# A change to a kernel

A Trainium2 kernel in raw Bass. Each change is traced through the code before it is run; then its result is given, and at the end why.

## The inputs

From the reference program:

~~~python
D_MODEL = 1024
BATCH = 1
SEQ = 1024
DEPTH = 1
DEC_BATCH = 8
DEC_SEQ = 1
PAST_LEN = 4096
PAGE_SIZE = 128
N_GROUPS = 4
W_GRP = D_MODEL // N_GROUPS
HEAD_DIM = 64
H_A = W_GRP // HEAD_DIM
H_C = W_GRP // HEAD_DIM
H_M = 4
HEAD_DIM_M = W_GRP // H_M
G_B = 4
GB_DIM = W_GRP // G_B
CHUNK = 128
QBLK = 128
C_PAIRS = ((128, 1), (512, 4), (2048, 16))
C_WIN = 2048
N_MEM = 256
N_BUCKETS = 32
MAX_DIST = 2048
CONV_W = 3
D_FF = ((8 * D_MODEL // 3 + 127) // 128) * 128
FORGET_BIAS_MEAN = 2.0
EPS = 1e-6
NEG = -1e30
PROJ_WIDTHS = (W_GRP, W_GRP, W_GRP, H_A, W_GRP, W_GRP, W_GRP, W_GRP, W_GRP, W_GRP)
D_IN = sum(PROJ_WIDTHS)
kernel_name = 'hybrid_fox_sgu_dilated_mem_decoder_step'
_drawn_inputs = setup_inputs
def setup_inputs(seed: int = 0) -> dict:
    key = jax.random.key(seed)
    ks = iter(jax.random.split(key, 40))
    def nrm(shape, scale=1.0):
        return scale * jax.random.normal(next(ks), shape, jnp.float32)
    n_pages = PAST_LEN // PAGE_SIZE
    n_used = DEC_BATCH * n_pages
    n_pool = n_used + (n_used + 3) // 4
    cw = min(C_WIN, PAST_LEN)
    page_table = jax.random.permutation(next(ks), n_pool)[:n_used].reshape(DEC_BATCH, n_pages).astype(jnp.int32)
    return {
        'x_prompt': nrm((BATCH, SEQ, D_MODEL)),
        'x_sample': nrm((DEC_BATCH, DEC_SEQ, D_MODEL)),
        'mem_prompt': nrm((BATCH, N_MEM, D_MODEL)),
        'cache_a_k': nrm((DEPTH, n_pool, PAGE_SIZE, H_A, HEAD_DIM)),
        'cache_a_v': nrm((DEPTH, n_pool, PAGE_SIZE, H_A, HEAD_DIM)),
        'cache_a_logf': jax.nn.log_sigmoid(FORGET_BIAS_MEAN + nrm((DEPTH, n_pool, PAGE_SIZE, H_A))),
        'cache_c_k': nrm((DEPTH, DEC_BATCH, cw, H_C, HEAD_DIM)),
        'cache_c_v': nrm((DEPTH, DEC_BATCH, cw, H_C, HEAD_DIM)),
        'cache_mem_k': nrm((DEPTH, DEC_BATCH, N_MEM, H_M, HEAD_DIM_M)),
        'cache_mem_v': nrm((DEPTH, DEC_BATCH, N_MEM, H_M, HEAD_DIM_M)),
        'state_ffn_conv': nrm((DEPTH, DEC_BATCH, CONV_W - 1, 2 * D_FF)),
        'page_table': page_table,
        'norm_mix': 1.0 + nrm((DEPTH, D_MODEL), 0.02),
        'w_in': nrm((DEPTH, D_MODEL, D_IN), D_MODEL ** -0.5),
        'b_forget': FORGET_BIAS_MEAN + nrm((DEPTH, H_A), 0.5),
        'qk_gain': 1.0 + nrm((DEPTH, 6, HEAD_DIM), 0.02),
        'w_spatial': nrm((DEPTH, G_B, CHUNK, CHUNK), CHUNK ** -0.5),
        'b_spatial': 1.0 + nrm((DEPTH, G_B, CHUNK), 0.1),
        'rel_bias': nrm((N_BUCKETS, H_C), 0.1),
        'norm_mem': 1.0 + nrm((DEPTH, D_MODEL), 0.02),
        'w_mem_kv': nrm((DEPTH, D_MODEL, 2 * W_GRP), D_MODEL ** -0.5),
        'norm_out': 1.0 + nrm((DEPTH, D_MODEL), 0.02),
        'w_out': nrm((DEPTH, D_MODEL, D_MODEL), D_MODEL ** -0.5),
        'norm_ffn': 1.0 + nrm((DEPTH, D_MODEL), 0.02),
        'w_up': nrm((DEPTH, D_MODEL, 2 * D_FF), D_MODEL ** -0.5),
        'conv_w': nrm((DEPTH, CONV_W, 2 * D_FF), CONV_W ** -0.5),
        'conv_b': nrm((DEPTH, 2 * D_FF), 0.02),
        'w_down': nrm((DEPTH, D_FF, D_MODEL), D_FF ** -0.5),
    }
def setup_inputs(seed=0):
    import zlib
    import numpy as np
    out = dict(_drawn_inputs(seed))
    spreads = {}
    factors = {'norm_mix': 2.825,
     'norm_mem': 2.837,
     'norm_out': 3.573,
     'norm_ffn': 2.936,
     'conv_b': 5.106}
    for name, (base, spread) in spreads.items():
        noise = np.random.default_rng([zlib.crc32(name.encode()), seed]).standard_normal(out[name].shape)
        drawn = base * np.exp(spread * noise) if base else spread * noise
        out[name] = jnp.asarray(drawn.astype(out[name].dtype))
    for name, factor in factors.items():
        out[name] = (out[name] * factor).astype(out[name].dtype)
    return out
~~~

## The kernel

This version passes the check below. Parts that the changes do not touch are left out, as marked.

~~~python
import math
import numpy as np
import concourse.bass as bass
from concourse import mybir
from concourse.alu_op_type import AluOpType as ALU
from contextlib import ExitStack
P = 128
DM, SEQ, NSAMP, NMEM = 1024, 1024, 8, 256
COLS = NSAMP + SEQ
KC = DM // P
NT = SEQ // P
WG, HD, NH = 256, 64, 4
DFF = 2816
FT = DFF // P
NGRP = FT // 2
# ... lines 16 to 71 left out
def build(nc, t):
# ... lines 73 to 77 left out
    with ctx:
# ... lines 79 to 144 left out
        rc, o2 = at("rc", [P, 2, 2], f32, o2)
# ... lines 146 to 168 left out
        qb, o = at("qb", [P, 8, WG], f32, o)
# ... lines 170 to 190 left out
        uhi, o6 = at("uhi", [P, 2, KC, 256], f32r, o6); ulo, o6 = at("ulo", [P, 2, KC, 256], f32r, o6)
# ... lines 192 to 194 left out
        fst, o6 = at("fst", [P, 2, DM], f32, o6)
        ahi, o6 = at("ahi", [P, 2, 2, COLS], f32r, o6); alo, o6 = at("alo", [P, 2, 2, COLS], f32r, o6)
        assert o6 <= x2off, (o6, x2off)
        ps = ctx.enter_context(nc.psum_tensor("ps", [P, 8, 512], f32))
# ... lines 199 to 219 left out
        def S(name):
            if name not in sems:
                sems[name] = ctx.enter_context(nc.semaphore(name))
            return sems[name]
# ... lines 224 to 243 left out
        def xwhere(i):
            c0, w = ((516, NMEM), (0, 516), (516, 516))[i // 8]
            return slice(c0, c0 + w), w, i % 8, 1 if i < 8 else 0
# ... lines 247 to 293 left out
        def load_pages(sp, pool, seq, group, slot, pages=range(4), dst=ring, sem="ring_ld"):
# ... lines 295 to 298 left out
        def ck_rows(cache, c, b0):
            if c == 0:
                v = cache[0, b0:b0 + 4, 1920:2048]
            elif c == 1:
# ... lines 303 to 390 left out
        def _(sp):
# ... lines 392 to 417 left out
            def outputs(k):
# ... lines 419 to 421 left out
                r = slice(tt * P, (tt + 1) * P)
# ... lines 423 to 452 left out
            for u, k in enumerate(units):
# ... lines 454 to 475 left out
                if k == (0, 4):
# ... lines 477 to 479 left out
                    sp.dma_start(qb[:, :, :], bass.AP(scr_qs.tensor, scr_qs[0].offset, [[0, P], [1, 8 * WG]]))\
# ... lines 481 to 515 left out
            for g in range(STEPS):
# ... lines 517 to 540 left out
                if g == 33:
                    sp.wait_ge(S("k_used"), NKA)
                    sp.wait_ge(S("qs_dram"), 48)
                    sp.dma_start(qb[:, :, :], bass.AP(scr_qs.tensor, scr_qs[1].offset, [[0, P], [1, 8 * WG]])).then_inc(S("qb_ld"), 16)
                if g - 1 in CMK_AT and CMK_AT[g - 1] + 4 < NCM:
                    k_load(NKA + 4 + CMK_AT[g - 1])
                if g == 46:
                    sp.wait_ge(S("k_used"), NKA + 6)
                    sp.dma_start(qb[:, :, :], bass.AP(scr_qs.tensor, scr_qs[2].offset, [[0, P], [1, 8 * WG]])).then_inc(S("qb_ld"), 16)
# ... lines 550 to 567 left out
            for h in range(NH):
                c = slice(h * HD, (h + 1) * HD)
# ... lines 570 to 585 left out
            for d in range(2, KC):
                if d >= 4:
                    sp.wait_ge(S("wo_split"), d - 1)
                    sp.dma_start(wost[d % 2][:, :, :], t["w_outL"][DORD[d]]).then_inc(S(f"wo_ld{d % 2}"), 16)
                if d < 6:
                    sp.dma_start(fst0[:, d - 2], upL[0, (d - 2) // 2, d % 2]).then_inc(S("f0_ld"), 16)
            sp.wait_ge(S("wo_split"), KC)
            def f_piece(i, src):
                sp.dma_start(fst[:, i % 2], src).then_inc(S(f"f_ld{i % 2}"), 16)
            for p in range(4, 8):
                if p >= 6:
                    sp.wait_ge(S("f_split"), p - 1)
# ... lines 598 to 611 stand in the diff
            for d in range(KC - 1):
                sp.wait_ge(S("f_free"), 4 + 12 * (NGRP - 1) + d + 1)
                sp.dma_start(t["o_yT"][:, d, :], x2[:, d, :]).then_inc(S("out"), 16)
            for ch in range(3):
                sp.wait_ge(S("last_add"), ch + 1)
                cs = slice(ch * CH, (ch + 1) * CH)
                sp.dma_start(t["o_yT"][:, KC - 1, cs], x2[:, KC - 1, cs]).then_inc(S("out"), 16)
            sp.wait_ge(S("out"), 16 * (1 + 1 + 1 + KC - 1 + 3))
        class PassTargets:
            def __init__(self, eng):
                self.eng, self.cur = eng, {}
            def wait(self, name, c):
                if c > self.cur.get(name, 0):
                    self.cur[name] = c
                    self.eng.wait_ge(S(name), c)
# ... lines 627 to 646 left out
        OPART = (slice(0, NSAMP + 3 * P), slice(NSAMP + 3 * P, NSAMP + 6 * P), slice(NSAMP + 6 * P, COLS))
# ... lines 648 to 652 left out
        def _(pe):
# ... lines 654 to 685 left out
            def page_sums():
                pe.wait_ge(S("lsuf"), 1)
                pe.wait_ge(S("lft_cp"), 2)
                for i in range(2):
                    v = slice(i * 512, (i + 1) * 512)
# ... lines 691 to 721 left out
            for u, k in enumerate(units):
# ... lines 723 to 735 left out
                elif bank[k] in (2, 3):
                    pe.wait_ge(S("rtab"), 4)
                c0 = 0 if tt == "S" else (516 + tt * P if b == 5 else NSAMP + tt * P)
                for kc in range(KC):
# ... lines 740 to 754 left out
                    elif kc == KC - 1:
# ... lines 756 to 927 left out
            def product(par, lhs_hi, lhs_lo, rhs_hi, rhs_lo, nk, before=None):
                for n in range(nk):
# ... lines 930 to 933 left out
                    for ch in range(3):
                        out = ps[:, 3 * par + ch, 0:CH]
                        cs = slice(ch * CH, (ch + 1) * CH)
# ... lines 937 to 971 left out
            for n, kc in enumerate(DORD):
                for ch in range(3):
                    out = ps[:, 3 + ch, 0:CH]
                    cs = slice(ch * CH, (ch + 1) * CH)
# ... lines 976 to 988 left out
            def up(k, before=None):
                half, j = k % 2, k // 2
                return product(k % 2, lambda kc: uhi[:, half, kc, j * P:(j + 1) * P],
                               lambda kc: ulo[:, half, kc, j * P:(j + 1) * P],
                               lambda kc: hhi[:, kc, :], lambda kc: hlo[:, kc, :], KC, before)
            def down(d, gp):
                return product(d % 2, lambda f: dhi[:, f, d * P:(d + 1) * P], lambda f: dlo[:, f, d * P:(d + 1) * P],
                               lambda f: ahi[:, gp, f, :], lambda f: alo[:, gp, f, :], 2)
            for k in range(4):
                pe.wait_ge(S("f_split"), 4)
                if k == 0:
                    pe.wait_ge(S("x2_add"), 7)
                elif k == 1:
                    pe.wait_ge(S("x2_add"), 8)
                else:
                    pe.wait_ge(S("f_free"), k - 1)
# ... lines 1005 to 1020 stand in the diff
                product(d % 2, lambda f: dlast_hi[:, f, d * P:(d + 1) * P], lambda f: dlast_lo[:, f, d * P:(d + 1) * P],
                        lambda f: ahi[:, 0, f, :], lambda f: alo[:, 0, f, :], 2).then_inc(S("f_pe"), 1)
            d = slice((KC - 1) * P, KC * P)
            pe.wait_ge(S("f_free"), 4 + 12 * (NGRP - 1) + KC - 2)
            for ch in range(3):
                out, cs = ps[:, 3 + ch, 0:CH], slice(ch * CH, (ch + 1) * CH)
                for f in range(2):
                    pe.matmul(out, dlast_hi[:, f, d], ahi[:, 0, f, cs], start=(f == 0), stop=False)
                    pe.matmul(out, dlast_hi[:, f, d], alo[:, 0, f, cs], start=False, stop=False)
                    m = pe.matmul(out, dlast_lo[:, f, d], ahi[:, 0, f, cs], start=False, stop=(f == 1))
                m.then_inc(S("last_pe"), 1)
        def ffn_waits(e, G):
            def w(name, base, per):
                e.wait_ge(S(name), base + per * (G - 1) if G else base - min(per, 4))
            return w
        @block.scalar
        def _(act):
            def split_hi(q):
# ... lines 1039 to 1042 left out
                act.activation(whi[:, q % NW, 0:w], wst[:, q % 4, 0:w], ACT.Copy).then_inc(S("w_hi"), 1)
            def x_hi(i):
# ... lines 1045 to 1048 left out
                act.activation(hhi[:, kc, c], xslot(i), ACT.Copy, scale=gain[:, g, kc:kc + 1]).then_inc(S("x_hi"), 1)
# ... lines 1050 to 1074 left out
            def second_half():
                for i in range(2 * KC, 3 * KC):
                    x_hi(i)
                    x_square(i)
                    if i in (19, 20):
                        act.wait_ge(S("lft_pe"), 4 * (i - 18))
                        act.activation(lft[:, i - 19].rearrange("p h c -> p (h c)"), ps[:, 4 + i - 19, :], ACT.Copy)\
                            .then_inc(S("lft_cp"), 1)
                act.wait_ge(S("lsuf"), 1)
            def bias_copies():
                act.wait_ge(S("rdram"), 32)
                for i in range(2):
                    act.wait_ge(S("lft_pe"), 8 + i + 1)
                    for b4 in range(4):
                        v = ps[:, 4 + i, :].rearrange("p (h b g) -> p b g h", h=NH, b=4)[:, b4]
                        m = act.activation(biasA[:, 4 * i + b4], v, ACT.Copy)
                    m.then_inc(S("lft_cp"), 1)
            for u, k in enumerate(units):
# ... lines 1093 to 1103 left out
                if b in COPY or b == 2:
                    if tt != "S":
                        wait_zo_free(act, k)
                    elif b == 1:
                        act.wait_ge(S("zs_norm"), 1)
                if b in COPY:
# ... lines 1110 to 1112 left out
                    m = act.activation(dst[:, c0:c0 + w], z[:, c0:c0 + w], ACT.Copy, scale=rx)
                if b == 2:
                    m = act.activation(dst[:, 0:512], z[:, :], ACT.Gelu_apprx_tanh, scale=rx)
                if b in NORM:
# ... lines 1117 to 1119 left out
                    m = act.activation(sq[0:r, NI[k] % 2, 0:nh * HD], z[:, c0:c0 + nh * HD], ACT.Square, scale=rx)
# ... lines 1121 to 1131 left out
                if k == (2, 4):
                    act.wait_ge(S("csum_pe"), 2)
                    act.activation(crow[:, 0, :], ps[0:32, 7, 64:64 + P], ACT.Copy).then_inc(S("crow"), 1)
                    act.activation(crow[:, 2, :], ones[0:32, :], ACT.Copy, scale=0.0).then_inc(S("crow"), 1)
# ... lines 1136 to 1139 left out
            def hi(H, piece):
                T_.wait("p_tp", PN[(H, piece)])
                i, p = int(piece[1]), H % 2
                if not two(H):
                    for a in range(2):
                        r0 = a * HD
                        if piece[0] == "q":
                            m = act.activation((q1c if i else qhl)[0:HD, p, a * 512:(a + 1) * 512], ps[r0:r0 + HD, 3, 0:512], ACT.Copy,
                                               scale=gcol(H, r0))
                        else:
                            c, z = slice(a * NMEM, (a + 1) * NMEM), ps[r0:r0 + HD, 3, 0:NMEM]
                            act.activation(khh[HD:P, p, c], z, ACT.Copy)
                            m = act.activation(khh[0:HD, p, c], z, ACT.Copy)
                    m.then_inc(S("p_hi"), 1)
                    return
                c, r0 = slice(i * 512, i * 512 + 512), p * HD
                if piece[0] == "q":
                    z = ps[r0:r0 + HD, 3 if H else FIRST[piece], 0:512]
                    act.activation(qhl[0:HD, p, c], z, ACT.Copy, scale=gcol(H, r0))
                    m = act.activation(q1c[0:HD, p, c], z, ACT.Copy, scale=gcol(H, r0))
                else:
                    z = ps[r0:r0 + HD, 3 if H else FIRST[piece], 0:512]
                    act.activation(khh[HD:P, p, c], z, ACT.Copy)
                    m = act.activation(khh[0:HD, p, c], z, ACT.Copy)
                m.then_inc(S("p_hi"), 1)
            def ex(g):
# ... lines 1166 to 1169 left out
                if two(g // NT):
                    m = act.activation(lg[:, g % 2, 0:W], lg[:, g % 2, 0:W], ACT.Exp, scale=-1.0, bias=nm[:, g % 2, 0:1])
                else:
                    for a in range(2):
                        c = slice(a * NMEM, (a + 1) * NMEM)
                        m = act.activation(lg[:, g % 2, c], SBANK(g % 2)[:, c], ACT.Exp, bias=nm[:, g % 2, 1 + a:2 + a])
                m.then_inc(S("s_exp"), 1)
            def eva(g):
# ... lines 1178 to 1180 left out
                act.activation(pts[:, g % 2, 0:nb, :].rearrange("p b c -> p (b c)"), ps[:, 4, 0:nb * P],
                               ACT.Copy).then_inc(S("s_eva"), 1)
            def set_copy(n, k):
# ... lines 1184 to 1186 left out
                act.activation(mkd[:, n, :], ps[:, 7, 0:WG], ACT.Copy).then_inc(S("acc_cp"), 1)
# ... lines 1188 to 1205 left out
            def w_out_hi(d):
# ... lines 1207 to 1209 left out
                act.activation(wohi[:, d % 2], wost[d % 2][:, :, :], ACT.Copy).then_inc(S("wo_hi"), 1)
            def turn_hi(x):
                r = NSAMP if XT[x] == "S" else P
                act.wait_ge(S("ot_pe"), x + 1)
                act.activation(ocols(hhi, x), OBANK(x, r), ACT.Copy).then_inc(S("o_hi"), 1)
# ... lines 1215 to 1274 left out
            def up_hi(i, src):
                half, q4 = i // 2, i % 2
                act.activation(uhi[:, half, 4 * q4:4 * q4 + 4, :].rearrange("p k c -> p (k c)"), src, ACT.Copy)\
                    .then_inc(S("f_hi"), 1)
# ... lines 1279 to 1290 left out
            for n, kc in enumerate(DORD):
# ... lines 1292 to 1294 left out
                act.activation(hhi[:, kc, :], x2[:, kc, :], ACT.Copy, scale=gain[:, 3, kc:kc + 1]).then_inc(S("h2_hi"), 1)
# ... lines 1296 to 1299 left out
            act.activation(rstd_bc[:, 0:NSAMP], ps[:, 6, 0:NSAMP], ACT.Sqrt, scale=1.0 / DM, bias=epsc[:, 0:1])                .then_inc(S("ms_cp"), 1)
            act.activation(rstd_bc[:, 520:COLS], ps[:, 7, :], ACT.Sqrt, scale=1.0 / DM, bias=epsc[:, 0:1]).then_inc(S("ms_cp"), 1)
            act.wait_ge(S("ms_pe"), 2)
            act.activation(rstd_bc[:, NSAMP:520], ps[:, 6, :], ACT.Sqrt, scale=1.0 / DM, bias=epsc[:, 0:1]).then_inc(S("ms_cp"), 1)
            def chain_affine(w, k, ft):
                cb = convA if k % 2 == 0 else convG
                w("f_free", 4 + k + 1, 12)
                act.activation(cb[:, NSAMP:COLS], uu[:, NSAMP:COLS], ACT.Identity, scale=conv[:, 2, ft],
# ... lines 1308 to 1311 left out
            def chain_hi(w, j, gp, first=False):
# ... lines 1313 to 1315 left out
                act.activation(ahi[:, gp, j, :], convA[:, :], ACT.Copy).then_inc(S("a_hi"), 1)
            def fts(G, half, j):
                return slice(half * FT + 2 * G + j, half * FT + 2 * G + j + 1)
            def group(w, G, gp, downs, ups):
                first = G == 0
                for k in range(4):
                    if downs and k < 2:
                        w(f"f_ld{k}", 16 * 3, 48)
                        w("f_pe", 4, 12)
                        act.activation(dhi[:, k, :], fst[:, k], ACT.Copy).then_inc(S("f_hi"), 1)
                    if k == 2:
                        chain_silu(w, 0)
                        chain_hi(w, 0, gp, first)
                    chain_affine(w, k, fts(G, k % 2, k // 2))
                    if first and k >= 2:
                        for i in (2 * k - 4, 2 * k - 3):
                            act.wait_ge(S(f"f_ld{i % 2}"), 16 * (1 + i // 2))
                            act.wait_ge(S("f_pe"), k + 1)
                            up_hi(i, fst[:, i % 2])
                chain_silu(w, 1)
                chain_hi(w, 1, gp, first)
                if ups:
                    for i in range(4):
# ... lines 1339 to 1344 stand in the diff
                group(ffn_waits(act, G), G, G % 2, True, True)
            wl = ffn_waits(act, NGRP - 1)
            group(wl, NGRP - 1, 0, True, False)
            for k in range(2):
                act.wait_ge(S(f"f_ld{k}"), 16 * (3 + 3 * (NGRP - 2) + 1))
                act.wait_ge(S("f_pe"), 4 + 12 * (NGRP - 2) + 4)
                act.activation(dlast_hi[:, k, :], fst[:, k], ACT.Copy).then_inc(S("f_hi"), 1)
        @block.vector
        def _(dve):
            chain = [0]
            def link(ins):
                chain[0] += 1
                ins.then_inc(S("dve_chain"), 1)
                dve.wait_ge(S("dve_chain"), chain[0])
# ... lines 1359 to 1364 left out
            def tables():
                for s in (0, 2, 4):
                    link(dve.tensor_scalar(gq[:, s, :], gq[:, s, :], QSCALE, None, ALU.mult))
                dve.wait_ge(S("tab_ld"), 48)
                for j in range(3):
                    w = min(512, NR - 512 * j)
                    dve.wait_ge(S("rt_pe"), (1, 2, 6)[j])
                    dve.tensor_tensor(rtab[:, 512 * j:512 * j + w], ps[0:NH, (2, 3, 5)[j], 0:w], rtab[:, 512 * j:512 * j + w],
                                      ALU.add).then_inc(S("rtab"), 1)
                for c in range(3):
                    n = CROWS[c]
                    m = dve.tensor_scalar(bsamp[0:n, c, :], ps[0:n, 5, 256 + NH * c:256 + NH * c + NH],
                                          cv("lm")[0:n, c:c + 1], None, ALU.add)
# ... lines 1378 to 1390 left out
            def x_lo(i):
                dve.wait_ge(S("x_hi"), i + 1)
                c, w, kc, g = xwhere(i)
                dve.scalar_tensor_tensor(out=hlo[:, kc, c], in0=xslot(i), scalar=gain[:, g, kc:kc + 1],
                                         in1=hhi[:, kc, c].bitcast(f32), op0=ALU.mult, op1=ALU.subtract)\
# ... lines 1396 to 1404 left out
            tables()
            def second_half():
                stat_copy(1)
                for i in range(2 * KC, 3 * KC):
                    x_lo(i)
                dve.wait_ge(S("lft_cp"), 2)
                dve.wait_ge(S("dve_set"), 5)
                dve.wait_ge(S("rdram"), 32)
                flat = lft[:, :, :, :].rearrange("p i h c -> p (i h c)")
                link(dve.tensor_tensor_scan(lscan[:, :], lmask[:, :], flat, 0.0, ALU.mult, ALU.add))
                sc = lscan[:, :].rearrange("p (s g) -> p s g", g=PAGES)
                dve.tensor_tensor(lmask[:, :].rearrange("p (s g) -> p s g", g=PAGES),
# ... lines 1417 to 1425 stand in the diff
                dve.tensor_reduce(out=out, in_=kv.rearrange("p g (h e) -> p (g h) e", e=HD), axis=AX.X, op=ALU.add)\
                    .then_inc(S("k_used"), 1)
            def reduce_sq(k):
                c0, nh, g0 = NORM[k[0]]
                r, i = rows(k), NI[k]
                dve.wait_ge(S("act_z"), UI[k] + 1)
                if i >= 2:
                    dve.wait_ge(S("rs_norm"), i - 1)
                dve.tensor_reduce(out=ssn[0:r, i % 2, 0:nh], in_=sq[0:r, i % 2, 0:nh * HD].rearrange("p (h e) -> p h e", e=HD),
                                  axis=AX.X, op=ALU.add).then_inc(S("ss_dve"), 1)
            def finish_norm(k):
                c0, nh, g0 = NORM[k[0]]
# ... lines 1438 to 1445 left out
                dve.scalar_tensor_tensor(out=dst.rearrange("p (h e) -> p h e", e=HD), in0=z, scalar=rsx[0:r, xi(k):xi(k) + 1],
                                         in1=rsn[0:r, i % 2, 0:nh].unsqueeze(2).broadcast_to([r, nh, HD]),
                                         op0=ALU.mult, op1=ALU.mult).then_inc(S("dve_z"), 1)
                dve.wait_ge(S("dve_z"), DI[k] + 1)
                gained = [a for a in range(nh // NH) if k[1] == "S" or g0 + a in (1, 3, 5)]
                for a in gained:
                    w = dst[:, a * WG:(a + 1) * WG].rearrange("p (h e) -> p h e", e=HD)
                    m = dve.tensor_tensor(w, w, gq[0:r, g0 + a:g0 + a + 1, :].broadcast_to([r, NH, HD]), ALU.mult)
# ... lines 1454 to 1460 left out
            def forget(k):
# ... lines 1462 to 1468 left out
                dve.scalar_tensor_tensor(out=out, in0=zview(k)[:, WG:WG + NH], scalar=rsx[0:r, xi(k):xi(k) + 1],
                                         in1=pv("bf", r), op0=ALU.mult, op1=ALU.add).then_inc(S("dve_z"), 1)
            def gate(tt):
# ... lines 1472 to 1475 left out
                for g in range(NH):
                    c = slice(g * HD, (g + 1) * HD)
                    m = dve.scalar_tensor_tensor(out=ob[:, tt % 2, c], in0=ps[:, 4 + tt % 2, c],
                                                 scalar=pv("bs")[:, g:g + 1], in1=zo[:, prompt_no[k] % 4, c],
                                                 op0=ALU.add, op1=ALU.mult)
# ... lines 1481 to 1485 left out
            def new_key(g):
# ... lines 1487 to 1489 left out
                link(dve.tensor_tensor(prod8[:, 0, :], zs[:, qo:qo + WG], zs[:, ko:ko + WG], ALU.mult))
                link(dve.tensor_reduce(out=sn, in_=prod8[:, 0, :].rearrange("p (h e) -> p h e", e=HD), axis=AX.X,
                                       op=ALU.add))
                if g == 0:
                    link(dve.tensor_tensor(sn, sn, lf[0:8, 32:36], ALU.subtract))
                else:
                    link(dve.scalar_tensor_tensor(out=sn, in0=pv("rb0", 8), scalar=float(np.float32(math.log(3.0))),
                                                  in1=sn, op0=ALU.add, op1=ALU.add))
                d = small[0:8, g, 96:128].rearrange("p (b h) -> p b h", b=8)
                link(dve.tensor_tensor(d, sn.unsqueeze(1).broadcast_to([8, 8, NH]),
                                       cv("dm", 8).rearrange("p (b h) -> p b h", b=8), ALU.add))
            def maxima(g, lo_, hi_):
                c = slice(NH * lo_, NH * hi_)
# ... lines 1503 to 1508 left out
            def column_max(i):
# ... lines 1510 to 1512 left out
                dve.tensor_scalar(mxb[0:b - a, :], ones[0:b - a, :], mx[0:b - a], None, ALU.mult).then_inc(S("mx"), 1)
# ... lines 1514 to 1517 left out
            def subtract_a(half):
                T_.wait("gmax", half + 1)
                mb = small[:, 0, 64:96].rearrange("p (b h) -> p b h", b=8)
                for b in range(4 * half, 4 * half + 4):
                    i = dve.tensor_tensor(sA[:, b], sA[:, b], mb[:, b:b + 1, :].broadcast_to([P, PAGES, NH]), ALU.subtract)
                i.then_inc(S("sub"), 1)
            def subtract_cm(g):
# ... lines 1525 to 1529 left out
                dve.tensor_tensor(v, v, m.unsqueeze(1).broadcast_to([P, nc_, 32]), ALU.subtract).then_inc(S("sub"), 1)
            def new_weight(g):
                t3 = small[0:8, g, 96:128]
                link(dve.tensor_tensor(t3, small[0:8, g, 64:96], cv("e8", 8), ALU.mult))
                link(dve.tensor_reduce(out=small[0:8, g, 132:136], in_=t3.rearrange("p (b h) -> p h b", b=8), axis=AX.X,
                                       op=ALU.add))
                dve.tensor_tensor(small[0:8, g, 136:140], small[0:8, g, 128:132], small[0:8, g, 132:136], ALU.subtract)\
                    .then_inc(S("en_sub"), 1)
            def key_sums(g):
                T_.wait("e_act", 2 if g == 0 else g + 2)
                dve.tensor_reduce(out=small[:, g, 32:64].rearrange("p (b h) -> p b h", b=8), in_=gview(g), axis=AX.X,
                                  op=ALU.add).then_inc(S("esum"), 1)
            def forget_bias(half):
# ... lines 1543 to 1545 left out
                link(dve.tensor_tensor(v, v, biasA[:, 4 * half:4 * half + 4].rearrange("p b g h -> p (b g h)"), ALU.add))
            def early_softmax():
                forget_bias(0)
                new_key(0)
                maxima(0, 0, 4)
            T_ = PassTargets(dve)
            pending = None
            for u, k in enumerate(units):
                b, tt = k
                for q in CT[u]:
                    split_lo(q)
                grans = list(K_AT[u])
                def granule(n):
# ... lines 1559 to 1565 stand in the diff
                if u == 0:
                    dve.wait_ge(S("rs_row"), 1)
                if pending:
                    finish_norm(pending)
                    pending = None
                for n in grans:
                    granule(n)
                if k == (0, "S"):
                    second_half()
                if k == (0, 3):
                    stat_copy(2)
                    dve.wait_ge(S("rs_row"), 3)
# ... lines 1578 to 1583 left out
                if k == (1, NT - 1):
                    dve.wait_ge(S("dve_z"), DI[k] + 1)
                    dve.scalar_tensor_tensor(out=fb[:, :], in0=fa[:, :], scalar=-1.0, in1=fa[:, :], op0=ALU.mult,
                                             op1=ALU.min).then_inc(S("forget"), 1)
                if k == (2, "S"):
# ... lines 1589 to 1592 left out
                    dve.tensor_tensor_scan(npre[:, :], cv("rs"), lf[:, 0:32], 0.0, ALU.mult, ALU.subtract)\
# ... lines 1594 to 1612 left out
            def lo(H, piece):
                T_.wait("p_hi", PN[(H, piece)])
                i, p = int(piece[1]), H % 2
                if not two(H):
                    for a in range(2):
                        r0 = a * HD
                        if piece[0] == "q":
                            q_, c = q1c if i else qhl, slice(a * 512, (a + 1) * 512)
                            m = dve.scalar_tensor_tensor(out=q_[HD:P, p, c], in0=ps[r0:r0 + HD, 3, 0:512], scalar=gcol(H, r0),
                                                         in1=q_[0:HD, p, c].bitcast(f32), op0=ALU.mult, op1=ALU.subtract)
                        else:
                            c = slice(a * NMEM, (a + 1) * NMEM)
# ... lines 1625 to 1628 left out
                c, r0 = slice(i * 512, i * 512 + 512), p * HD
                if piece[0] == "q":
                    m = dve.scalar_tensor_tensor(out=qhl[HD:P, p, c], in0=ps[r0:r0 + HD, 3 if H else FIRST[piece], 0:512],
                                                 scalar=gcol(H, r0), in1=qhl[0:HD, p, c].bitcast(f32),
                                                 op0=ALU.mult, op1=ALU.subtract)
# ... lines 1634 to 1651 left out
            def score(g):
# ... lines 1653 to 1656 left out
                if two(H):
# ... lines 1658 to 1666 left out
                    dve.tensor_tensor_reduce(out=lg[:, g % 2, 0:W], in0=SBANK(g % 2)[:, 0:W], in1=bias_, scale=-1.0,
                                             scalar=3.0e38, op0=ALU.add, op1=ALU.min, accum_out=nm[:, g % 2, 0:1])\
                        .then_inc(S("s_nm"), 1)
                else:
                    T_.wait("s_exp", g - 1)
                    dve.tensor_reduce(out=nm[:, g % 2, 1:3], in_=SBANK(g % 2)[:, 0:W].rearrange("p (a c) -> p a c", a=2), axis=AX.X,
                                      op=ALU.max, negate=True).then_inc(S("s_nm"), 1)
            def evb(g):
                nb = nblk(g)
                if nb > 4:
                    T_.wait("s_tpb", big_to[g + 1])
                    T_.wait("s_pv", g - 1)
                    dve.tensor_copy(pts[:, g % 2, 4:nb, :].rearrange("p b c -> p (b c)"),
                                    ps[:, 5, 0:(nb - 4) * P]).then_inc(S("s_evb"), 1)
            def out(g):
                grp, hh = HEADS[g // NT]
# ... lines 1683 to 1696 stand in the diff
                grp, c, b0 = cm[i]
                nk = CROWS[c] if grp == DIL else P
                kv = ring[0:nk, i % 4]
                T_.wait("qb_ld", 32 if grp == DIL else 48)
                T_.wait(f"ring_ld{i % 4}", k_total(NKA + i))
                link(dve.tensor_tensor(kv, kv, qb[0:nk, b0:b0 + 4, :], ALU.mult))
                dst = (sC if grp == DIL else sM)[0:nk, c, b0:b0 + 4, :]
                dve.tensor_reduce(out=dst, in_=kv.rearrange("p b (h e) -> p (b h) e", e=HD), axis=AX.X, op=ALU.add)\
                    .then_inc(S("k_used"), 1)
            def dil_bias():
                T_.wait("k_used", NKA + 6)
                for c in range(3):
                    nk = CROWS[c]
                    m = dve.tensor_tensor(sC[0:nk, c], sC[0:nk, c], bsamp[0:nk, c:c + 1, :].broadcast_to([nk, 8, NH]),
                                          ALU.add)
                link(m)
            def w_out(d):
                dve.wait_ge(S(f"wo_ld{d % 2}"), 16 * (d // 2 + 1))
                g = gain[:, 2, :].unsqueeze(2).broadcast_to([P, KC, P])
                dve.tensor_tensor(wost[d % 2][:, :, :], wost[d % 2][:, :, :], g, ALU.mult).then_inc(S("wo_gain"), 1)
# ... lines 1717 to 1720 left out
            def scale_early(tt):
                T_.wait("rs_o", 2)
                dve.tensor_scalar(oN[:, tt, 0:WG], oN[:, tt, 0:WG], rso[:, tt:tt + 1], None, ALU.mult)
                v = oN[:, tt, 2 * WG:4 * WG].rearrange("p (g c) -> p g c", g=2)
                dve.tensor_tensor(v, v, rso[:, 8 + tt:24 + tt:8].unsqueeze(2).broadcast_to([P, 2, WG]), ALU.mult)
            def scale_last(x):
                tt = XT[x]
                T_.wait("rs_o", 3 if x < 2 else 4 if x < 5 else 5)
                dve.tensor_scalar(oN[:, tt, WG:2 * WG], oN[:, tt, WG:2 * WG], rso[:, 24 + tt:25 + tt], None, ALU.mult)\
# ... lines 1730 to 1733 left out
            def bc(ap):
                return ap.unsqueeze(2).broadcast_to([8, NH, HD])
            def sample_gate():
                link(dve.tensor_tensor(by_head(prod8[:, 1, :]), by_head(v_), bc(pv("w00", 8)), ALU.mult))
                link(dve.tensor_tensor(by_head(prod8[:, 1, :]), by_head(prod8[:, 1, :]), bc(pv("b0", 8)), ALU.add))
                dve.tensor_tensor(oS[:, 2, :], prod8[:, 1, :], u_, ALU.mult).then_inc(S("oS"), 1)
                dve.wait_ge(S("oS"), 1)
            def sample_out(g):
                dve.wait_ge(S("acc_ld"), 16 * 12)
                if g == 0:
                    link(dve.tensor_tensor(acc8[:, 0:2], acc8[:, 0:2], acc8[:, 2:4], ALU.add))
                    link(dve.tensor_tensor(acc8[:, 0], acc8[:, 0], acc8[:, 1], ALU.add))
# ... lines 1746 to 1751 left out
                if g < 2:
                    link(dve.tensor_tensor(dd, den, en, ALU.add))
                    link(dve.reciprocal(rd, dd))
                    link(dve.tensor_tensor(by_head(prod8[:, 0, :]), by_head(vv), bc(en), ALU.mult))
                    link(dve.tensor_tensor(prod8[:, 0, :], prod8[:, 0, :], acc, ALU.add))
                    dve.tensor_tensor(by_head(oS[:, pos, :]), by_head(prod8[:, 0, :]), bc(rd), ALU.mult)\
                        .then_inc(S("oS"), 1)
                    dve.wait_ge(S("oS"), g + 2)
                else:
                    link(dve.reciprocal(rd, den))
                    dve.tensor_tensor(by_head(oS[:, pos, :]), by_head(acc), bc(rd), ALU.mult).then_inc(S("oS"), 1)
# ... lines 1763 to 1766 left out
            for g in range(STEPS + 3):
                H, s = divmod(g, NT)
                if 0 <= g - 2 < STEPS:
                    evb(g - 2)
                if g < STEPS:
                    score(g)
                piece = prep_piece(*divmod(g - 1, NT)) if g else None
                if piece:
                    lo((g - 1) // NT + 1, piece)
                if g in K_STEP:
                    n = K_STEP[g]
                    T_.wait(f"ring_ld{n % 4}", k_total(n))
# ... lines 1779 to 1785 stand in the diff
                if g in TURN_MAX:
                    column_max(TURN_MAX[g])
                if g in SEND_MAX:
                    max_copy(SEND_MAX[g])
                if g == 2:
                    subtract_a(0)
                if g == 32:
                    forget_bias(1)
                    maxima(0, 4, 8)
                if g == 35:
                    subtract_a(1)
                    new_weight(0)
# ... lines 1798 to 1851 left out
            dve.tensor_tensor(oS[:, :, :], oS[:, :, :], rso[0:8, 32:36].unsqueeze(2).broadcast_to([8, 4, WG]), ALU.mult)\
                .then_inc(S("o_scaled"), 1)
            turn_lo(8)
            def add_x(d):
# ... lines 1856 to 1861 left out
                if d < 2:
                    for ch, cs in enumerate(OPART):
                        m = dve.tensor_tensor(x2[:, e, cs], ps[:, 3 * d + ch, 0:cs.stop - cs.start], x2[:, e, cs], ALU.add)
                else:
                    m = dve.tensor_tensor(c3(x2[:, e, :]), U3(d % 2), c3(x2[:, e, :]), ALU.add)
                m.then_inc(S("x2_add"), 1)
            def up_lo(i, src):
                half, q4 = i // 2, i % 2
                v = (slice(None), half, slice(4 * q4, 4 * q4 + 4))
                dve.tensor_tensor(ulo[v].rearrange("p k c -> p (k c)"), src,
                                  uhi[v].rearrange("p k c -> p (k c)").bitcast(f32), ALU.subtract).then_inc(S("f_split"), 1)
            def add_sq(d):
# ... lines 1874 to 1876 left out
                else:
                    dve.wait_ge(S("sacc"), d)
                    dve.tensor_tensor(sacc[:, :], sacc[:, :], sqx[:, :], ALU.add).then_inc(S("sacc"), 1)
            for d in range(KC):
# ... lines 1881 to 1888 left out
                if d >= 4:
                    dve.wait_ge(S("f_hi"), d - 3)
                    up_lo(d - 4, fst0[:, d - 4])
            for n, kc in enumerate(DORD):
# ... lines 1893 to 1895 left out
                dve.scalar_tensor_tensor(out=hlo[:, kc, :], in0=x2[:, kc, :], scalar=gain[:, 3, kc:kc + 1],
                                         in1=hhi[:, kc, :].bitcast(f32), op0=ALU.mult, op1=ALU.subtract)\
                    .then_inc(S("h2_split"), 1)
            add_sq(KC - 1)
            def bt(a):
                return a.unsqueeze(2).broadcast_to([P, 2 * FT, NSAMP])
            tmp = u10[:, :, 10:18]
            dve.wait_ge(S("x2_ldb"), 80)
            link(dve.tensor_tensor(sbase[:, :, :], stT[:, :, 0, :], bt(conv[:, 0, :]), ALU.mult))
            link(dve.tensor_tensor(tmp, stT[:, :, 1, :], bt(conv[:, 1, :]), ALU.mult))
            link(dve.tensor_tensor(sbase[:, :, :], sbase[:, :, :], tmp, ALU.add))
            link(dve.tensor_tensor(sbase[:, :, :], sbase[:, :, :], bt(conv[:, 3, :]), ALU.add))
            link(dve.tensor_copy(u10[:, :, 10:18], stT[:, :, 1, :]))
            dve.wait_ge(S("ms_cp"), 3)
            link(dve.reciprocal(rstd_bc[:, :], rstd_bc[:, :]))
            def fts(G, half, j):
                return slice(half * FT + 2 * G + j, half * FT + 2 * G + j + 1)
            def unit(w, G, k, ft, between=None):
                cb = convA if k % 2 == 0 else convG
                if k > 0 or G > 0:
                    w("tap2", 4 + k, 4)
                w("f_pe", 4 + k + 1, 12)
                dve.tensor_tensor(c3(uu[:, :]), U3(k % 2), c3(rstd_bc[:, :]), ALU.mult).then_inc(S("f_free"), 1)
                w("f_free", 4 + k + 1, 12)
                dve.tensor_copy(u10[:, ft, 0:2], uu[:, COLS - 2:COLS].unsqueeze(1))
                dve.tensor_copy(u10[:, ft, 2:10], uu[:, 0:NSAMP].unsqueeze(1))
                dve.scalar_tensor_tensor(out=cb[:, 0:NSAMP], in0=uu[:, 0:NSAMP], scalar=conv[:, 2, ft],
                                         in1=sbase[:, ft, :].rearrange("p o b -> p (o b)"), op0=ALU.mult, op1=ALU.add)\
# ... lines 1924 to 1929 left out
                dve.scalar_tensor_tensor(out=pc, in0=uu[:, NSAMP - 1:COLS - 1], scalar=conv[:, 1, ft], in1=pc,
                                         op0=ALU.mult, op1=ALU.add).then_inc(S("tap1"), 1)
# ... lines 1932 to 1934 left out
                dve.scalar_tensor_tensor(out=pc, in0=uu[:, NSAMP - 2:COLS - 2], scalar=conv[:, 0, ft], in1=pc,
                                         op0=ALU.mult, op1=ALU.add).then_inc(S("tap2"), 1)
            def gated(w, j, gp, between=None):
                w("silu", 2 + j + 1, 2)
                w("tap2", 4 + 2 * j + 2, 4)
                dve.tensor_tensor(convA[:, :], convA[:, :], convG[:, :], ALU.mult).then_inc(S("cmul"), 1)
# ... lines 1941 to 1946 left out
            def add_down(w, d, G=None):
                w("f_pe", 8 + d + 1, 12)
                dve.tensor_tensor(c3(x2[:, d, :]), U3(d % 2), c3(x2[:, d, :]), ALU.add).then_inc(S("f_free"), 1)
            def last_down_lo(k):
                dve.wait_ge(S("f_hi"), 8 + 6 * (NGRP - 2) + 2 + k + 1)
                dve.tensor_tensor(dlast_lo[:, k, :], fst[:, k], dlast_hi[:, k, :].bitcast(f32), ALU.subtract)\
                    .then_inc(S("f_split"), 1)
            def group(w, G, gp, downs, ups):
                G0 = G == 0
                for k in range(4):
                    if downs and k < 2:
                        w("f_hi", 8 + k + 1, 6)
                        dve.tensor_tensor(dlo[:, k, :], fst[:, k], dhi[:, k, :].bitcast(f32), ALU.subtract)\
                            .then_inc(S("f_split"), 1)
                    if k == 2:
                        gated(w, 0, gp)
                    unit(w, G, k, fts(G, k % 2, k // 2), (lambda: add_down(w, 0)) if downs and k == 3 else None)
                    if G0 and k >= 2:
                        for i in (2 * k - 4, 2 * k - 3):
                            dve.wait_ge(S("f_hi"), 4 + i + 1)
                            up_lo(i, fst[:, i % 2])
                if downs:
                    add_down(w, 1)
                gated(w, 1, gp, (lambda: add_down(w, 2)) if downs else None)
                if downs:
# ... lines 1972 to 1979 stand in the diff
            group(w0, 0, 0, False, False)
            for G in range(1, NGRP - 1):
                group(ffn_waits(dve, G), G, G % 2, True, True)
            group(ffn_waits(dve, NGRP - 1), NGRP - 1, 0, True, False)
            for d in range(KC - 1):
                dve.wait_ge(S("f_pe"), 4 + 12 * (NGRP - 1) + d + 1)
                dve.tensor_tensor(c3(x2[:, d, :]), U3(d % 2), c3(x2[:, d, :]), ALU.add).then_inc(S("f_free"), 1)
            for ch in range(3):
                dve.wait_ge(S("last_pe"), ch + 1)
                cs = slice(ch * CH, (ch + 1) * CH)
                dve.tensor_tensor(x2[:, KC - 1, cs], ps[:, 3 + ch, 0:CH], x2[:, KC - 1, cs], ALU.add).then_inc(S("last_add"), 1)
        @block.gpsimd
        def _(pool):
            pool.memset(nhalf[:, :], -0.5).then_inc(S("pool_chain"), 1)
            chain = [1]
            def inverse_rms(out, src, width, done, value):
                r = src.shape[0]
                n = src.shape[1]
                pool.tensor_scalar(out, src, 1.0 / width, EPS, ALU.mult, ALU.add).then_inc(S("pool_chain"), 1)
                chain[0] += 1
                pool.wait_ge(S("pool_chain"), chain[0])
                pool.tensor_tensor(out, out, nhalf[0:r, 0:n], ALU.pow).then_inc(S(done), 1)
            def x_add(i):
# ... lines 2003 to 2009 left out
                pool.tensor_tensor(sacx[:, c], sacx[:, c], (sqt0 if i % 2 else sqt1)[:, 0:w], ALU.add).then_inc(S("x_acc"), 1)
# ... lines 2011 to 2051 left out
            pool.wait_ge(S("q_ones"), 1)
            pool.memset(q1c[HD:HD + 2, 1, :].bitcast(f32), 1.0).then_inc(S("q_ones"), 1)
            pool.wait_ge(S("q_ones"), 2)
            for k in range(NV):
                if k == 54:
                    pool.wait_ge(S("o_sq"), 16)
                    inverse_rms(rso[:, 0:16], sso[:, 0:16], WG, "rs_o", 1)
                if k == 62:
                    pool.wait_ge(S("o_sq"), 24)
                    inverse_rms(rso[:, 16:24], sso[:, 16:24], WG, "rs_o", 2)
                v_load(k)
            for n, a, b in ((26, 6, 8), (29, 3, 6), (32, 0, 3)):
                pool.wait_ge(S("o_sq"), n)
# ... lines 2065 to 2070 stand in the diff
           conv_w, conv_b, w_down):
    import concourse.bacc as bacc
    from concourse.bass_utils import run_bass_kernel_spmd as run
    a = lambda x: np.asarray(x)
    xp, xs, mem = a(x_prompt)[0], a(x_sample)[:, 0], a(mem_prompt)[0]
    fmaj = lambda x: x.T.reshape(KC, P, -1).transpose(1, 0, 2)
    vec = lambda v: a(v).reshape(-1, P).T
    order = [0, 1, 4, 5, 2, 3, 6, 7]
    state = a(state_ffn_conv)[0].reshape(NSAMP, 2, 2 * FT, P).transpose(3, 2, 1, 0)
    wide = lambda v: np.broadcast_to(a(v).reshape(1, -1), (P, a(v).size))
    cw, cb = a(conv_w)[0], a(conv_b)[0]
    prm = np.concatenate([
        vec(cw[0]), vec(cw[1]), vec(cw[2]), vec(cb),
# ... lines 2084 to 2086 left out
    wu = a(w_up)[0].reshape(2, 4, P, 2, NGRP, 256)
    arrays = {
# ... lines 2089 to 2095 left out
        "w_upL": wu.transpose(4, 3, 0, 2, 1, 5).reshape(NGRP, 2, 2, P, 4 * 256),
# ... lines 2097 to 2123 left out
~~~

## The check

Each version is built for the chip and then run in the instruction-level simulator with its race detector on. The run must end, and the outputs must be finite and agree with the reference within bounds. A version can fail by a data race, a semaphore race, a deadlock, NaN or inf, wrong values, a read of memory that it has not written, or a refusal by the build. The simulator fills memory that was never written with NaN and refuses most reads of bytes that still belong to an earlier tile.

## Change 1, to the kernel above

~~~diff
--- before.py
+++ after.py
@@ -598,14 +598,25 @@
                 f_piece(p, upL[p // 4, (p % 4) // 2, p % 2])
             for G in range(1, NGRP - 1):
                 for i in range(6):
-                    sp.wait_ge(S("f_split"), G * 6 + (i + 1))
+                    if i < 2:
+                        if G > 1:
+                            sp.wait_ge(S("u_lo"), 16 * (4 * (G - 2) + 3 + i))
+                        else:
+                            sp.wait_ge(S("f_split"), 7 + i)
+                    elif i < 4:
+                        sp.wait_ge(S("f_split"), 8 + 2 * (G - 1) + i - 1)
+                    else:
+                        sp.wait_ge(S("u_lo"), 16 * (4 * (G - 1) + i - 3))
                     if i < 2:
                         f_piece(i, dnL[G * 2 + (i - 2)])
                     else:
                         f_piece(i, upL[G + 1, (i - 2) // 2, i % 2])
             for i in range(4):
+                if i < 2:
+                    sp.wait_ge(S("u_lo"), 16 * (4 * (NGRP - 3) + 3 + i))
+                else:
+                    sp.wait_ge(S("f_split"), 8 + 2 * (NGRP - 2) + i - 1)
                 p = 8 + 6 * (NGRP - 2) + i
-                sp.wait_ge(S("f_split"), p - 1)
                 f_piece(p, dnL[2 * (NGRP - 2) + i])
             sp.wait_ge(S("a_split"), 2 * NGRP)
             sp.dma_start(t["o_u10"], u10[:, :, :]).then_inc(S("out"), 16)
@@ -1005,16 +1016,18 @@
                 up(k, h2_ready if k == 0 else None).then_inc(S("f_pe"), 1)
             for G in range(1, NGRP):
                 for k in range(4):
-                    if k < 2:
-                        pe.wait_ge(S("f_split"), 6 * G + 2 * k)
+                    if k < 2 and G == 1:
+                        pe.wait_ge(S("f_split"), 6 + 2 * k)
+                    elif k < 2:
+                        pe.wait_ge(S("u_lo"), 16 * (4 * (G - 2) + 2 * (k + 1)))
                     pe.wait_ge(S("f_free"), 12 * (G - 1) + 3 + k)
                     up(k).then_inc(S("f_pe"), 1)
-                pe.wait_ge(S("f_split"), 6 * G + 4)
+                pe.wait_ge(S("f_split"), 8 + 2 * G)
                 pe.wait_ge(S("a_split"), 2 * G)
                 for d in range(KC):
                     pe.wait_ge(S("f_free"), 12 * (G - 1) + 7 + d)
                     down(d, 1 - G % 2).then_inc(S("f_pe"), 1)
-            pe.wait_ge(S("f_split"), 6 * NGRP)
+            pe.wait_ge(S("f_split"), 8 + 2 * (NGRP - 2) + 4)
             pe.wait_ge(S("a_split"), 2 * NGRP)
             for d in range(KC - 1):
                 pe.wait_ge(S("f_free"), 4 + 12 * (NGRP - 1) + d - 1)
@@ -1339,6 +1352,9 @@
                         w(f"f_ld{i % 2}", 16 * (4 + i // 2), 48)
                         w("f_pe", 7 + i // 2, 12)
                         up_hi(i, fst[:, i % 2])
+                        v = (slice(None), i // 2, slice(4 * (i % 2), 4 * (i % 2) + 4))
+                        act.activation(ulo[v].rearrange("p k c -> p (k c)"), uhi[v].rearrange("p k c -> p (k c)").bitcast(f32),
+                                       ACT.Copy, scale=-1.0).then_inc(S("u_neg"), 1)
             w0 = ffn_waits(act, 0)
             group(w0, 0, 0, False, False)
             for G in range(1, NGRP - 1):
@@ -1417,9 +1433,12 @@
                                   sc[:, :, PAGES - 1:PAGES].broadcast_to([P, 2 * NH * P // PAGES, PAGES]), sc, ALU.subtract)\
                     .then_inc(S("lsuf"), 1)
                 dve.wait_ge(S("rs_row"), 2)
+            multiplied = {}
             def k_mul(n):
                 kv = ring[:, n % 4]
-                dve.tensor_tensor(kv, kv, qb[:, n // 8:n // 8 + 1, :].broadcast_to([P, 4, WG]), ALU.mult).then_inc(S("k_mul"), 1)
+                dve.tensor_tensor(kv, kv, qb[:, n // 8:n // 8 + 1, :].broadcast_to([P, 4, WG]), ALU.mult).then_inc(S("dve_chain"), 1)
+                chain[0] += 1
+                multiplied[n] = chain[0]
             def k_sum(n):
                 kv = ring[:, n % 4]
                 out = sA[:, n // 8, 4 * (n % 8):4 * (n % 8) + 4, :]
@@ -1559,7 +1578,7 @@
                     dve.wait_ge(S("qb_ld"), 16)
                     dve.wait_ge(S(f"ring_ld{n % 4}"), k_total(n))
                     k_mul(n)
-                    dve.wait_ge(S("k_mul"), n + 1)
+                    dve.wait_ge(S("dve_chain"), multiplied[n])
                     k_sum(n)
                 if grans:
                     granule(grans.pop(0))
@@ -1683,14 +1702,16 @@
                 T_.wait("s_pv", g + 1)
                 col = OCOL[grp] + hh * HD
                 if two(g // NT):
-                    dve.reciprocal(rc[:, g % 2, 0:1], ps[:, 6, HD:HD + 1]).then_inc(S("s_rc"), 1)
-                    T_.wait("s_rc", g + 1)
+                    dve.reciprocal(rc[:, g % 2, 0:1], ps[:, 6, HD:HD + 1]).then_inc(S("dve_chain"), 1)
+                    chain[0] += 1
+                    T_.wait("dve_chain", chain[0])
                     dve.tensor_scalar(oN[:, qtile(g), col:col + HD], ps[:, 6, 0:HD], rc[:, g % 2, 0:1],
                                       None, ALU.mult).then_inc(S("s_o"), 1)
                 else:
                     z = ps[:, 6, 0:2 * (HD + 1)].rearrange("p (a e) -> p a e", a=2)
-                    dve.reciprocal(rc[:, g % 2, :].unsqueeze(2), z[:, :, HD:HD + 1]).then_inc(S("s_rc"), 1)
-                    T_.wait("s_rc", g + 1)
+                    dve.reciprocal(rc[:, g % 2, :].unsqueeze(2), z[:, :, HD:HD + 1]).then_inc(S("dve_chain"), 1)
+                    chain[0] += 1
+                    T_.wait("dve_chain", chain[0])
                     dve.tensor_tensor(oN[:, qtile(g), col:col + 2 * HD].rearrange("p (a e) -> p a e", a=2), z[:, :, 0:HD],
                                       rc[:, g % 2, :].unsqueeze(2).broadcast_to([P, 2, HD]), ALU.mult).then_inc(S("s_o"), 1)
             def cm_dot(i):
@@ -1779,7 +1800,7 @@
                     k_mul(n)
                 if g - 1 in K_STEP:
                     n = K_STEP[g - 1]
-                    T_.wait("k_mul", n + 1)
+                    T_.wait("dve_chain", multiplied[n])
                     k_sum(n)
                 if g >= 3:
                     out(g - 3)
@@ -1972,8 +1993,7 @@
                     for d in range(3, KC):
                         add_down(w, d)
                         if ups and d < KC - 1:
-                            w("f_hi", 10 + d - 2, 6)
-                            up_lo(d - 3, fst[:, (d - 3) % 2])
+                            pass
                         elif not ups and d in (3, 4):
                             last_down_lo(d - 3)
             w0 = ffn_waits(dve, 0)
@@ -2065,6 +2085,11 @@
                 inverse_rms(rso[:, 24 + a:24 + b], sso[:, 24 + a:24 + b], WG, "rs_o", n)
             pool.wait_ge(S("o_sq"), 36)
             inverse_rms(rso[0:8, 32:36], sso[0:8, 32:36], WG, "rs_o", 4)
+            for n in range(4 * (NGRP - 2)):
+                v = (slice(None), n % 4 // 2, slice(4 * (n % 2), 4 * (n % 2) + 4))
+                pool.wait_ge(S("u_neg"), n + 1)
+                pool.dma_start(ulo[v].rearrange("p k c -> p (k c)"), fst[:, n % 2], accum_op=ALU.add).then_inc(S("u_lo"), 16)
+                pool.wait_ge(S("u_lo"), 16 * (n + 1))
 def kernel(x_prompt, x_sample, mem_prompt, cache_a_k, cache_a_v, cache_a_logf, cache_c_k, cache_c_v,
            cache_mem_k, cache_mem_v, state_ffn_conv, page_table, norm_mix, w_in, b_forget, qk_gain,
            w_spatial, b_spatial, rel_bias, norm_mem, w_mem_kv, norm_out, w_out, norm_ffn, w_up,
~~~

### Trace

1. The diff, hunk by hunk.
- SP: the waits before `f_piece` use `u_lo` or new `f_split` counts; buffer `fst`, two slots.
- PE: the waits before `up` and `down` take `u_lo` and rebased `f_split`; `uhi`, `ulo`, `dhi`, `dlo`.
- ACT: after each `up_hi` in the `ups` loop, a second activation writes `ulo[v]` from `uhi[v]` with scale -1.0 and increments `u_neg`.
- DVE `k_mul`: increments `dve_chain` and records `multiplied[n]`; the granule and `K_STEP` waits follow. `out(g)`: the reciprocal uses `dve_chain` instead of `s_rc`.
- DVE group: `up_lo` is removed for groups 1 to 9.
- Pool: 36 accumulating DMAs add `fst` onto `ulo` and increment `u_lo` by 16.

2. Counts of `f_split`. NGRP = 11. The initial four `up_lo` give 4 and group 0 gives 4 more, making 8. Each group G from 1 to 10 now adds only its two `dlo`, so after the `dlo` of group G the count is 8 + 2G. PE waits for `8 + 2 * G` before `down`: 10 at G = 1, 18 at G = 5, 28 at G = 10. The two `last_down_lo` bring 30, and the final wait is 8 + 18 + 4 = 30. These agree.

3. Does SP overwrite an `fst` slot too early?
- G = 1, i = 0, 1: waits `f_split` 7 and 8, the splits of pieces 2 and 3 in group 0. Right.
- G = 1, i = 2, 3: waits 9 and 10, the two `dlo`. Right.
- G = 1, i = 4, 5: waits `u_lo` 16 and 32, the DMAs that read up pieces 0 and 1. Right.
- G = 5, i = 0: waits 16 * 15; group 4 owns DMAs 13 to 16, and number 15 read slot 0. Right.
- The tail: i = 0, 1 wait 16 * 35 and 16 * 36, the last two of the 36 DMAs; i = 2, 3 wait 27 and 28, the `dlo` of group 10.
ACT's own reads of `fst` precede `u_neg` on its in-order queue, and the DMA waits for `u_neg`. The slot accounting is sound.

4. Does PE read `ulo` before it is complete? At G = 1 the waits are `f_split` 6 and 8, the two halves from group 0. At G = 2, k = 0 waits 32 and k = 1 waits 64: two pieces of half 0, then two of half 1. At G = 10, k = 1 waits 16 * 36 = 576, which is the total. For k = 2, 3 the halves have been awaited already. These counts close too.

5. May ACT write `ulo` while PE still reads the old contents? The preceding `w("f_pe", 7 + i // 2, 12)` gives 7 for half 0 and 8 for half 1 at G = 1. The ups of G = 1 are `f_pe` 5 to 8, half 0 being numbers 5 and 7. All readers of that half are finished, for `ulo` as for `uhi`. The previous DMA into the same piece was awaited by PE before those ups, so it is ordered as well.

6. Pool DMAs. Index n maps to half `n % 4 // 2`, quarter `n % 2` and slot `n % 2`, the same as i. Each waits for `u_neg` n + 1 and then for its own full `u_lo`, so no two accumulates are in flight on one semaphore. The Trainium skill's DMA page ties accumulate and casts to GpSimd's software path, and this DMA is issued there; a float32r destination from a float32 source is a cast, allowed on the same path. The skill does not say whether accumulate and cast combine. Arithmetically -hi + src is the wanted low part. The load of `fst` was awaited by ACT on `f_ld`, which reaches Pool through `u_neg`. Both sides lie in SBUF.

7. The added ACT instruction and its neighbour. `up_hi(i, fst[:, i % 2])` issues `act.activation(uhi[:, half, 4 * q4:4 * q4 + 4, :]..., src, ACT.Copy).then_inc(S("f_hi"), 1)`. The very next ACT instruction is `act.activation(ulo[v]..., uhi[v]....bitcast(f32), ACT.Copy, scale=-1.0)`. For i = 0 the written range is half 0, k 0 to 3, and the read range is v = (all, 0, 0:4), identical bytes. What orders the read after the write? The printed waits, `f_ld` and `f_pe`, stand before `up_hi`. Between the two activations there is no `wait_ge`, on `f_hi` or on anything else. The body of `up_hi` is printed whole and has no wait.

8. Does ACT's queue order suffice? Strict FIFO gives issue order. The Trainium skill's VectorE page, in its DRAIN warning, says that a same-engine read after write is unsafe without a semaphore, and names a measured ScalarE case where an accumulator output used as the next `scale` was stale. The kernel follows that rule on DVE: `link` waits after every dependent producer, and `k_mul` is awaited before `k_sum`. The two `khh` copies in `hi`, another printed ACT pair, both read PSUM and are not producer and consumer. Nothing orders the pair in step 7. It recurs for all 36 pieces, i = 0 of G = 1 through i = 3 of G = 9.

9. The DVE counter merges. `k_mul` increments `dve_chain` and adds one to `chain[0]`; later `link` calls count on from there, so every wait value matches the total increments by one engine. With n recorded at step g and `T_.wait("dve_chain", multiplied[n])` at g + 1, the target is reached by the multiply itself, since DVE completes in FIFO order. If `PassTargets` skips the wait, a higher count has already been awaited. In `out(g)` the reciprocal is awaited at the current total. Whether a left-out line still waits on `s_rc` or `k_mul` cannot be seen; none of the printed lines does.

10. Removed DVE work. `f_hi` is still incremented by ACT alone in the same amounts: 2 + 4 per group. `w("f_hi", 8 + k + 1, 6)` and `last_down_lo` with 8 + 54 + 2 + k + 1 stay reachable. No cycle appears: in the FFN groups ACT does not wait for Pool directly, and Pool waits only for ACT.

11. Weighing. The slot reuse, PE waits and counter merges hold. The one fault is the unordered write and read of `uhi` by two adjacent ACT instructions, present on every schedule and first met in group 1. The combination of accumulate with a float32r destination is a smaller uncertainty. The forecast is that the race detector reports a data race on `uhi` between `up_hi` and the negating activation.

Verdict before the run: it fails with a data race (chance of passing: 8 in 100).

### Result

The version failed with a data race.

~~~text
RaceCondition: Single-core race (core 0)
READ(uhi_136) without proper synchronization with prior op WRITE(uhi_136) which is Activation instruction #663, but this READ is only synchronized with Activation instructions through #661.
Prior Instruction I-16670 : ACT Activation wait:S[f_pe]>=7 out=[dt.float32r@uhi_136_set:[[4096, 128], [1, 1024]]] in=[dt.float32@fst_142_set:[[2048, 128], [1, 1024]], 0, 1, 0] func=ActivationFunctionType.Copy  update:S[f_hi]++1
Current Instruction I-16671 : ACT Activation out=[dt.float32r@ulo_137_set:[[4096, 128], [1, 1024]]] in=[dt.float32@uhi_136_set:[[4096, 128], [1, 1024]], 0, -1, 0] func=ActivationFunctionType.Copy  update:S[u_neg]++1
~~~

## Trying a fix

Step 7 found it: I-16670 (Activation #663, `f_pe` >= 7) is `up_hi` for group 1, i = 0; I-16671 is the negating read of `uhi`, covered only through #661. A wait on `f_hi` between them, counted per piece, is what is missing.

~~~diff
--- before.py
+++ after.py
@@ -1353,4 +1353,5 @@
                         w("f_pe", 7 + i // 2, 12)
                         up_hi(i, fst[:, i % 2])
+                        w("f_hi", 10 + i + 1, 6)
                         v = (slice(None), i // 2, slice(4 * (i % 2), 4 * (i % 2) + 4))
                         act.activation(ulo[v].rearrange("p k c -> p (k c)"), uhi[v].rearrange("p k c -> p (k c)").bitcast(f32),
~~~

Before group 1 `f_hi` stands at 8; two `dhi` make 10, and piece i makes 11 + i, with 6 more per group. The wait therefore names exactly the preceding `up_hi`, which is already issued, so it cannot deadlock. The slot and `u_lo` counts close. The main risk is a second fault behind this one: the accumulating DMA from float32 into float32r `ulo`, in its values or its support. A pass is likelier than not. Chance of passing: 80 in 100.

The patched version passed the check.

The pass confirms that one `f_hi` wait per up piece closes the race; the patched version was not run on a chip. The wait cures the fault and adds no more order than the read of `uhi` needs. It keeps the whole change. The counts in the forecast hold.

## Why change 1 failed

The deciding rule, stated by the Trainium skill's VectorE page, is that queue order alone does not order a same-engine read after a write. Before the change, DVE read `uhi` in `up_lo`, after `w("f_hi", 10 + d - 2, 6)`; the change removed that wait with the work.

Whether a chip would give wrong values was not run and is unclear. The page measured stale DVE tails, a stale DVE statistic used as a scalar and a stale ScalarE accumulator operand, not a whole-range ScalarE stream like this one.

The trace in hindsight. The forecast was right, and by the real cause. Step 7 decided it, with step 8 supplying the rule. Recounted and sound: `f_split` 8, 28 and 30, `u_lo` 240 and 576, and 36 DMAs.

Step 10 is false in "Pool waits only for ACT": the added loop also has `pool.wait_ge(S("u_lo"), 16 * (n + 1))`, a wait on its own DMA, which makes no cycle.

The patched version settles for the simulator the doubt of step 6 on accumulating into float32r, and the unseen `s_rc` and `k_mul` waits of step 9. That DMA on a chip is not run. Step 9 rested partly on left-out lines. No second fault showed.

To carry over. When work moves from one engine to another, check whether the new instruction reads what an earlier instruction on that engine wrote, with no wait on that write between them; the semaphore wait that ordered the old reader does not move with it.
